# A change to a kernel

A Trainium2 kernel in raw Bass. Each change is traced through the code before it is run; then its result is given, and at the end why.

## The inputs

From the reference program:

~~~python
D_MODEL = 1024
BATCH = 1
SEQ = 256
DEPTH = 2
CHUNK = 64
N_MIXERS = 2
N_ATTN_LAYERS = (DEPTH + 1) // 2
N_REC_LAYERS = DEPTH // 2
N_HEADS = 16
HEAD_DIM = D_MODEL // N_HEADS
LEFT_CHUNKS = 8
BAND_CHUNKS = LEFT_CHUNKS + 1
BAND = BAND_CHUNKS * CHUNK
MAX_REL_DIST = 128
N_REL = 2 * MAX_REL_DIST + 1
NEG_INF = -1e30
D_RNN = D_MODEL
N_RG_BLOCKS = 8
RG_BLOCK = D_RNN // N_RG_BLOCKS
CONV_WIDTH = 4
RG_C = 8.0
D_FF = 4 * D_MODEL
RMS_EPS = 1e-6
DEPTH_2 = 1
HEAD_DIM_2 = 64
ATTN_WIDTH = D_MODEL // 2
N_ATTN_HEADS = ATTN_WIDTH // HEAD_DIM_2
N_KV_HEADS = 2
KV_WIDTH = N_KV_HEADS * HEAD_DIM_2
WINDOW = 128
BLOCK = 128
ROPE_THETA = 500000.0
ROTARY_DIM = HEAD_DIM_2 // 4
POOL_WINDOWS = (2, 4, 8, 16)
N_POOL_GROUPS = len(POOL_WINDOWS)
POOL_WIDTH = D_MODEL // 2
POOL_GROUP_WIDTH = POOL_WIDTH // N_POOL_GROUPS
MIX_WIDTH = ATTN_WIDTH + POOL_WIDTH
IN_WIDTH = ATTN_WIDTH + 2 * KV_WIDTH + POOL_WIDTH
D_FF_2 = 2816
EPS = 1e-6
_drawn_inputs = setup_inputs
def setup_inputs(seed=0):
    out = dict(first_inputs(seed))
    for name, value in second_inputs(seed + 1).items():
        if name != "x":
            out[name + "_2"] = value
    return out
def setup_inputs(seed=0):
    import zlib
    import numpy as np
    out = dict(_drawn_inputs(seed))
    spreads = {}
    factors = {'rec_b_ga': 28.226,
     'rec_b_gx': 8.0,
     'rec_b_o': 4.418,
     'sink_logits_2': 30.501,
     'ffn2_norm_2': 3.067}
    for name, (base, spread) in spreads.items():
        noise = np.random.default_rng([zlib.crc32(name.encode()), seed]).standard_normal(out[name].shape)
        drawn = base * np.exp(spread * noise) if base else spread * noise
        out[name] = jnp.asarray(drawn.astype(out[name].dtype))
    for name, factor in factors.items():
        out[name] = (out[name] * factor).astype(out[name].dtype)
    return out
~~~

## The kernel

This version passes the check below. Parts that the changes do not touch are left out, as marked.

~~~python
from dataclasses import dataclass, field
import numpy as np
import concourse.bass as bass
from concourse import mybir
F32 = mybir.dt.float32
F32R = mybir.dt.float32r
BF16 = mybir.dt.bfloat16
ACT = mybir.ActivationFunctionType
ALU = mybir.AluOpType
P = 128
S = 256
T = S // P
D = 1024
KB = D // P
EPS = 1e-6
HD = 64
QSCALE = HD ** -0.5
N_HEADS, CHUNK, MAX_REL = 16, 64, 128
CONV = 4
D_FF, D_FF_2 = 4096, 2816
# ... lines 21 to 26 stand in the diff
PIECE = 2048
RING = 3
RAW = 6
LOOK = RING - 1
# ... lines 31 to 34 left out
L0, M0, L1, M1, F1, X2, F2 = range(7)
# ... lines 36 to 52 left out
N_V, N_QK, N_WO = 0, 4, 12
FM0 = Ffn(M0, 16, 1, 16, 0)
N_REC, N_RO = 48, 56
FM1 = Ffn(M1, 60, 1, 16, 16)
FF1 = Ffn(F1, 92, 2, 11, 32)
N_MIX, N_OUT = 125, 130
FF2 = Ffn(F2, 134, 2, 11, 43)
TOTAL = 167
G_NU2 = 32
def bcast(ap, *dims):
    return bass.AP(tensor=ap.tensor, offset=ap.offset, ap=[list(ap.ap[0])] + [list(d) for d in dims])
def pair(ap):
    return ap.rearrange("p (b s) -> p b s", b=2)
def r32(ap):
    return ap.bitcast(F32)
def build(nc, A, out):
# ... lines 69 to 71 left out
    w_hi = [sb(f"w_hi{i}", [P, PIECE], F32R) for i in range(RING)]
    w_lo = [sb(f"w_lo{i}", [P, PIECE], F32R) for i in range(RING)]
    h = sb("h", [P, T, D])
    xT_hi, xT_lo = sb("xT_hi", [P, KB, S], F32R), sb("xT_lo", [P, KB, S], F32R)
    z_hi, z_lo = sb("z_hi", [P, 3, 2 * S], F32R), sb("z_lo", [P, 3, 2 * S], F32R)
    rms = sb("rms", [P, S])
    ident, ones = sb("ident", [P, P]), sb("ones", [P, S])
    zeros = sb("zeros", [P, P], BF16)
    diag = sb("diag", [P, T, P])
    rstd, rstd2, var = sb("rstd", [P, T]), sb("rstd2", [P, T]), sb("var", [P, T])
# ... lines 82 to 88 left out
    pool_w = sb("pool_w", [P, PG, P])
    tiny = sb("tiny", [P, 6, 4])
    sink = sb("sink", [P, HEADS_2])
    vbuf = sb("v", [P, T, D])
    work_bytes = 47 * 1024
    work = nc.alloc_sbuf_tensor("work", [P, work_bytes // 4], F32)
    bank = [nc.alloc_psum_tensor(f"bank{i}", [P, 512], F32)[:, :] for i in range(8)]
    acc = [[bank[0], bank[1]], [bank[2], bank[3]]]
    def at(kib, *shape):
        n, o = int(np.prod(shape)), int(kib * 256)
        assert (o + n) * 4 <= work_bytes, (kib, shape)
        v = work[:, o:o + n]
        if len(shape) == 1:
            return v
        names = "abcd"[:len(shape)]
        return v.rearrange(f"p ({' '.join(names)}) -> p {' '.join(names)}", **dict(zip(names, shape)))
# ... lines 105 to 107 left out
    def col(name, k):
        return cols[:, col_at[name] + k:col_at[name] + k + 1]
    def vec(name, i=0):
        return cols[:, col_at[name] + i * KB:col_at[name] + (i + 1) * KB]
    sem = nc.alloc_semaphore
    landed = [sem(f"landed{i}") for i in range(RAW)]
    hi_done, lo_done, used = sem("hi_done"), sem("lo_done"), sem("used")
# ... lines 115 to 123 stand in the diff
    acc_done, h_added, ss_done = sem("acc_done"), sem("h_added"), sem("ss_done")
    turned, xhi_done, xlo_done = sem("turned"), sem("xhi_done"), sem("xlo_done")
    ss_both, var_done, rstd_done, diag_done, spread_done, rms_done = (sem(n) for n in (
        "ss_both", "var_done", "rstd_done", "diag_done", "spread_done", "rms_done"))
    hn_done, hn_ss, hn_var, hn_rstd, rstd_both = (sem(n) for n in ("hn_done", "hn_ss", "hn_var", "hn_rstd", "rstd_both"))
    v_closed, last_closed = sem("v_closed"), sem("last_closed")
    z_t, z_f, zhi_done, zlo_done = sem("z_t"), sem("z_f"), sem("zhi_done"), sem("zlo_done")
    z_g, z_s = sem("z_g"), sem("z_s")
    sp_step, sp_exp, er_near, er_far, bias_done, v_done, qk_left = (sem(n) for n in (
        "sp_step", "sp_exp", "er_near", "er_far", "bias_done", "v_done", "qk_left"))
    oT_turned, mix_hi, mix_lo = sem("oT_turned"), sem("mix_hi"), sem("mix_lo")
    conv_pad, x_left, y_left, conv_first, conv_tap, gates_done, r_done, ig_done, nt_done, bx_done = (sem(n) for n in (
        "conv_pad", "x_left", "y_left", "conv_first", "conv_tap", "gates_done", "r_done", "ig_done", "nt_done",
        "bx_done"))
# ... lines 138 to 146 stand in the diff
        "last_h", "last_ss", "last_sum", "last_var", "last_root", "last_r", "last_hn", "last_left", "last_right"))
    def u_src(w, c):
        return w.rearrange("(k p) c -> p k c", p=P)[:, :, c:c + 2 * P]
    def d_src(w, r):
        return w[r:r + 2 * P, :].rearrange("(k p) c -> p k c", p=P)
    def ffn_pieces(ups, down, pairs):
        order = [u_src(w, 0) for w in ups]
        for p in range(1, pairs):
# ... lines 155 to 162 stand in the diff
    pieces += ffn_pieces([A["w1"][0]], A["w2"][0], FM0.pairs)
    pieces += [u_src(A["w_in"], m * 2 * P) for m in range(8)]
# ... lines 165 to 171 stand in the diff
    vec_rows = at(0, 2, P)
# ... lines 173 to 179 stand in the diff
    gains = [vec("norm_mix0"), vec("norm_mlp0"), vec("norm_mix1"), vec("norm_mlp1"), gg, vec("mix_norm"),
             vec("ffn2_norm")]
    acc_scale = [None, 1.0, 1.0, 1.0, 1.0, 0.5, 1.0]
    tmp = [at(0, 2 * S), at(2, 2 * S), at(4, 2 * S)]
    table, er = at(4, FAR + 1), at(5.5, ER)
    sp = [at(7 + i / 16, KB) for i in range(6)]
    qT, kT, bias = at(24, KB, S), at(32, KB, S), at(8, N_HEADS, S)
    er_dram = nc.dram_tensor("er_scratch", [N_HEADS, ER], F32, kind="Internal").ap()
    BP = S + CONV - 1
    xb, xc, rr, nt = at(4, KB, BP), at(13, KB, S), at(21, KB, S), at(29, KB, S)
# ... lines 190 to 199 stand in the diff
    mx, nm, sm, rc, sd, es = (tiny[:, i, :] for i in range(6))
    class Heads:
        def __init__(self, name, pairs, widths, q, k, v, masks, pt, pp, sinks):
            self.pairs, self.widths, self.q, self.k, self.v, self.masks = pairs, widths, q, k, v, masks
# ... lines 204 to 206 left out
            self.tiles = [(t, kt) for t in range(T) for kt in range(widths[t] // P)]
            self.qkhi, self.qklo, self.s, self.tm, self.nm, self.ex, self.tr, self.pt0, self.pt1, self.pv, self.rc, \
                self.oo = (sem(f"{name}_{k}") for k in ("qkhi", "qklo", "s", "tm", "nm", "ex", "tr", "pt0", "pt1",
# ... lines 210 to 215 stand in the diff
               [at(3, 384), at(4.5, 384)], [at(0, 384), at(1.5, 384)], False)
    a2 = Heads("a2", HEADS_2 // 2, [S, S], q2, k2, v2, lambda j, hd, t: mask2[:, t, :],
               [at(34, 2 * S), at(44, 2 * S)], [at(0, 2 * S), at(2, 2 * S)], True)
# ... lines 219 to 222 left out
    def two(ap):
        return bcast(ap, [0, 2], [1, S])
    def row_bcast(a, n):
        return bass.AP(tensor=a.tensor, offset=a.offset, ap=[[0, P], [1, n]])
    def sync(e):
        for t in range(T):
            e.dma_start(h[:, t, :], A["x"][t * P:(t + 1) * P, :]).then_inc(x_in[t], 16)
        for n, src in enumerate(pieces):
            if n >= RAW:
                e.wait_ge(lo_done, n - RAW + 1)
            dst = raw[n % RAW].rearrange("p (k c) -> p k c", k=src.shape[1])
            e.dma_start(dst, src).then_inc(landed[n % RAW], 16)
# ... lines 235 to 242 left out
    def scalar(e):
        def hi(n):
            e.wait_ge(landed[n % RAW], 16 * (n // RAW + 1))
            if n >= RING:
                e.wait_ge(used, n - RING + 1)
            e.activation(w_hi[n % RING], raw[n % RAW], ACT.Copy).then_inc(hi_done, 1)
# ... lines 249 to 260 left out
        def turn(j, later):
            for t in range(T):
                square(j, 0, t)
            for k in range(4):
                x_hi(j, k)
            hi(later)
            for t in range(T):
                square(j, 1, t)
            for k in range(4, KB):
                x_hi(j, k)
# ... lines 271 to 305 left out
        def split_qk(a, j):
            for x, xh in ((a.q, qk_home(j)[0][0]), (a.k, qk_home(j)[0][1])):
                if j >= 2:
                    e.wait_ge(a.s, 2 * j - 2)
                e.activation(xh, x[:, j, :], ACT.Copy).then_inc(a.qkhi, 1)
# ... lines 311 to 321 left out
        def copy_turned(a, j):
            n = len(a.tiles) * P
            e.wait_ge(a.tr, 2 * j + 2)
            if j:
                e.wait_ge(a.pv, j)
            e.activation(a.pt[1][:, 0:n], bank[7][:, 0:n], ACT.Copy).then_inc(a.pt1, 1)
        def heads_to_xT(slot, dst, k):
            e.wait_ge(oT_turned, k + 1)
            e.activation(xT_hi[:, 2 * slot:2 * slot + 2, :], pair(dst), ACT.Copy).then_inc(mix_hi, 1)
# ... lines 331 to 341 left out
        for half in range(2):
# ... lines 343 to 395 left out
        def mixed(p):
# ... lines 397 to 400 left out
            for n in (2 * p, 2 * p + 1):
# ... lines 402 to 404 left out
                else:
                    e.wait_ge(used, N_REC + 8)
                e.activation(xT_hi[:, n, :], xc[:, n, :], ACT.Copy).then_inc(mix_hi, 1)
# ... lines 408 to 413 left out
        for n in range(KB):
            e.activation(rr[:, n, :], rr[:, n, :], ACT.Exp, scale=spn[:, n:n + 1]).then_inc(a_done, 1)
# ... lines 416 to 423 left out
        for n in (N_RO + 2, N_RO + 3, N_RO + 4):
            hi(n)
        turn(M1, N_RO + 3 + LOOK)
        feed_forward(FM1)
# ... lines 428 to 469 stand in the diff
        feed_forward(FF2)
        for t in range(T):
            for half in range(2):
                i = 2 * t + half
# ... lines 474 to 480 left out
            e.activation(res[:, t, 0:HALF], hn[:, t, 0:HALF], ACT.Copy,
                         scale=rstd[:, t:t + 1]).then_inc(last_left, 1)
    def vector(e):
        def lo(n):
            e.wait_ge(hi_done, n + 1)
            e.tensor_tensor(w_lo[n % RING], raw[n % RAW], r32(w_hi[n % RING]), ALU.subtract).then_inc(lo_done, 1)
        def add(j, n_next, half, t):
            here = slice(half * HALF, (half + 1) * HALF)
            if (half, t) == (1, 1):
                e.wait_ge(used, n_next)
# ... lines 491 to 523 left out
        def spread(j):
            e.wait_ge(spread_done, j + 1)
            e.tensor_copy(rms, bank[7][:, 0:S]).then_inc(rms_done, 1)
# ... lines 527 to 596 left out
        def split_qk(a, j):
            (q_hi, k_hi), (q_lo, k_lo) = qk_home(j)
            for i, (x, xh, xl) in enumerate(((a.q, q_hi, q_lo), (a.k, k_hi, k_lo))):
                e.wait_ge(a.qkhi, 2 * j + i + 1)
                e.tensor_tensor(xl, x[:, j, :], r32(xh), ALU.subtract).then_inc(a.qklo, 1)
        def mask_and_max(a, j, hd):
# ... lines 603 to 611 left out
            if a.sinks:
                mine = sink[:, 2 * j + hd:2 * j + hd + 1]
# ... lines 614 to 618 left out
            if j:
                e.wait_ge(a.ex, 2 * j + hd - 1)
            e.tensor_scalar(nm[:, c], mx[:, c], -1.0, None, ALU.mult).then_inc(a.nm, 1)
        def recips(a, j):
            e.wait_ge(a.ex, 2 * j + 2)
            if a.sinks:
                e.wait_ge(a.es, j + 1)
                e.tensor_tensor(sm, sm, es, ALU.add).then_inc(a.sa, 1)
                e.wait_ge(a.sa, j + 1)
            if j:
                e.wait_ge(a.oo, j)
            e.reciprocal(rc, sm).then_inc(a.rc, 1)
        def copy_turned(a, j):
            n = len(a.tiles) * P
            e.wait_ge(a.tr, 2 * j + 1)
            if j:
                e.wait_ge(a.pv, j)
            e.tensor_copy(a.pt[0][:, 0:n], bank[7][:, 0:n]).then_inc(a.pt0, 1)
        def store_o(a, j):
            e.wait_ge(a.pv, j + 1)
            e.wait_ge(a.rc, j + 1)
# ... lines 640 to 646 stand in the diff
            e.wait_ge(mix_hi, k + 1)
            e.tensor_tensor(xT_lo[:, here, :], pair(dst), r32(xT_hi[:, here, :]), ALU.subtract).then_inc(mix_lo, 1)
        def sp0():
# ... lines 650 to 685 left out
        def beside(a, j, first_waits=()):
            if j:
                recips(a, j - 1)
                copy_turned(a, j - 1)
            for hd in range(2):
                mask_and_max(a, j, hd)
# ... lines 692 to 828 left out
        turn(F1, FF1.n0)
        feed_forward(FF1)
        turn(X2, N_MIX)
        def mix_leave(m, dst, scale=1.0):
# ... lines 833 to 919 stand in the diff
        for t in range(T):
            for half in range(2):
                if (t, half) == (1, 1):
                    e.wait_ge(used, TOTAL)
                else:
                    e.wait_ge(last_closed, 2 * t + half if t else 1)
                here = slice(half * HALF, (half + 1) * HALF)
                e.scalar_tensor_tensor(out=h[:, t, here], in0=acc[t][half], scalar=0.5, in1=h[:, t, here],
                                       op0=ALU.mult, op1=ALU.add).then_inc(last_h, 1)
                e.wait_ge(last_h, 2 * t + half + 1)
# ... lines 930 to 935 left out
            e.tensor_tensor(v, ssq[:, 2 * t:2 * t + 1], ssq[:, 2 * t + 1:2 * t + 2], ALU.add).then_inc(last_sum, 1)
            e.wait_ge(last_sum, t + 1)
            e.tensor_scalar(v, v, 1.0 / D, EPS, ALU.mult, ALU.add).then_inc(last_var, 1)
            e.wait_ge(last_root, t + 1)
            e.reciprocal(rstd[:, t:t + 1], root[:, t:t + 1]).then_inc(last_r, 1)
# ... lines 941 to 943 left out
    def gpsimd(e):
        def rstds(j):
            e.wait_ge(var_done, j + 1)
            e.tensor_tensor(rstd, var, minus_half, ALU.pow).then_inc(rstd_done, 1)
# ... lines 948 to 999 left out
        e.wait_ge(ss_done, 4 * L1 + 4)
        for t in range(T):
            e.tensor_tensor(h[:, t, :], h[:, t, :], bo, ALU.add).then_inc(h_bo, 1)
        rstds(M1)
        e.dma_start(nf, row_bcast(A["norm_final"], D)).then_inc(in_norm_final, 16)
# ... lines 1005 to 1032 stand in the diff
        def split(n):
            e.wait_ge(hi_done, n + 1)
            e.wait_ge(lo_done, n + 1)
        def u_block(n, k, dst):
            whi = w_hi[n % RING].rearrange("p (k c) -> p k c", k=KB)
            wlo = w_lo[n % RING].rearrange("p (k c) -> p k c", k=KB)
            for b in range(2):
                o, cut = dst[:, b * S:(b + 1) * S], slice(b * P, (b + 1) * P)
                e.matmul(o, whi[:, k, cut], xT_hi[:, k, :], start=(k == 0 and b == 0), stop=False,
                         skip_group_check=True)
                e.matmul(o, whi[:, k, cut], xT_lo[:, k, :], start=False, stop=False, skip_group_check=True)
                last = e.matmul(o, wlo[:, k, cut], xT_hi[:, k, :], start=False, stop=(k == KB - 1),
                                skip_group_check=True)
            return last
        def u_piece(n, dst, between=None):
            split(n)
            for k in range(KB):
                mm = u_block(n, k, dst)
                if k == KB - 1:
                    mm.then_inc(used, 1)
                if between and k in between:
                    between[k]()
        def d_part(n, lhs, t, kks, halves, first=False, last=False):
            whi = w_hi[n % RING].rearrange("p (k c) -> p k c", k=2)
            wlo = w_lo[n % RING].rearrange("p (k c) -> p k c", k=2)
            for kk in kks:
                xhi, xlo = lhs(kk, t)
                for x, ws in ((xhi, (whi, wlo)), (xlo, (whi,))):
                    for w in ws:
                        for half in halves:
                            mm = e.matmul(acc[t][half], x, w[:, kk, half * 512:(half + 1) * 512],
                                          start=(first and kk == 0 and x is xhi and w is whi),
                                          stop=(last and kk == 1 and x is xlo), skip_group_check=True)
            return mm
        def d_piece(n, lhs, first=False):
            split(n)
            d_part(n, lhs, 0, (0, 1), (0, 1), first)
            d_part(n, lhs, 1, (0, 1), (0, 1), first).then_inc(used, 1)
        def from_xT(i):
            return lambda kk, t: (xT_hi[:, 2 * i + kk, t * P:(t + 1) * P], xT_lo[:, 2 * i + kk, t * P:(t + 1) * P])
        def from_z(s):
            return lambda kk, t: (z_hi[:, s, kk * S + t * P:kk * S + (t + 1) * P],
                                  z_lo[:, s, kk * S + t * P:kk * S + (t + 1) * P])
        def turn(j, k):
            for t in range(T):
                if j:
                    e.wait_ge(h_added, 4 * (j - 1) + 2 * (k // 4) + t + 1)
                else:
                    e.wait_ge(x_in[t], 16)
                if t == 0 and k >= 4:
# ... lines 1083 to 1097 stand in the diff
            d_part(n1, lhs1, 1, (0, 1), (0, 1)).then_inc(used, 1)
            d_part(n2, lhs2, 1, (0, 1), (0,), last=True).then_inc(closed, 1)
            d_part(n2, lhs2, 1, (0, 1), (1,), last=True).then_inc(used, 1)
        def first_u_piece(j, n, dst):
            split(n)
            for k in range(KB):
                e.wait_ge(xlo_done, KB * j + k + 1)
                mm = u_block(n, k, dst)
# ... lines 1106 to 1108 left out
            mm.then_inc(used, 1)
        def spread(j):
            for t in range(T):
                e.wait_ge(diag_done, 2 * j + t + 1)
                sp_ = e.matmul(bank[7][:, t * P:(t + 1) * P], ones[:, 0:P], diag[:, t, :], start=True, stop=True)
            sp_.then_inc(spread_done, 1)
        def feed_forward(f, j_next):
# ... lines 1116 to 1138 left out
            one, two = ((f.down(x), from_z(x % f.bufs)) for x in (p - 1, p))
            z_ready(p - 1)
            split(one[0])
            if j_next is None:
                d_part(*one, 0, (0, 1), (0, 1))
                z_ready(p)
                split(two[0])
                d_part(*two, 0, (0, 1), (0, 1), last=True).then_inc(last_closed, 1)
                closing_tokens(one, two, last_closed)
            else:
# ... lines 1149 to 1155 stand in the diff
            for hd in range(2):
                r = slice(hd * HD, (hd + 1) * HD)
                if j:
                    e.wait_ge(a.tm, 4 * j + 2 * hd - 2)
                for t in range(T):
                    dst, w, tok = bank[4 + hd][:, a.cut(t)], a.widths[t], slice(t * P, (t + 1) * P)
                    e.matmul(dst, q_hi[r, tok], k_hi[r, 0:w], start=True, stop=False)
                    e.matmul(dst, q_hi[r, tok], k_lo[r, 0:w], start=False, stop=False)
                    mm = e.matmul(dst, q_lo[r, tok], k_hi[r, 0:w], start=False, stop=True)
                mm.then_inc(a.s, 1)
        def turn_weights(a, j, hd):
            e.wait_ge(a.ex, 2 * j + hd + 1)
            if hd:
                e.wait_ge(a.pt0, j + 1)
            elif j:
                e.wait_ge(a.pt1, j)
            for i, (t, kt) in enumerate(a.tiles):
                o = a.off[t] + kt * P
                tr = e.transpose(bank[7][:, i * P:(i + 1) * P], a.pp[hd][:, o:o + P], ident)
            tr.then_inc(a.tr, 1)
        def apply_weights(a, j):
            e.wait_ge(a.pt0, j + 1)
            e.wait_ge(a.pt1, j + 1)
            if j:
                e.wait_ge(a.oo, j)
            for hd in range(2):
# ... lines 1182 to 1190 stand in the diff
            for i in range(4):
                tr = e.transpose(dst[:, i * P:(i + 1) * P], a.o[:, 2 * m + i // 2, i % 2, :], ident)
            tr.then_inc(oT_turned, 1)
# ... lines 1194 to 1205 left out
        one, two = (N_V + 2, from_xT(2)), (N_V + 3, from_xT(3))
# ... lines 1207 to 1210 left out
        d_part(*two, 0, (0, 1), (0, 1), last=True).then_inc(v_closed, 1)
        closing_tokens(one, two, v_closed)
        spread(L0)
        def qk_piece(m, steps=()):
            n, dst = N_QK + m, bank[1 + m % 3]
# ... lines 1216 to 1253 left out
        e.wait_ge(mix_lo, 2)
        d_part(N_WO, from_xT(0), 1, (0, 1), (0, 1), True).then_inc(used, 1)
# ... lines 1256 to 1262 left out
        d_part(N_WO + 1, from_xT(1), 1, (0, 1), (0, 1)).then_inc(used, 1)
        e.wait_ge(mix_lo, 3)
        apply_weights(a1, 6)
        one, two = (N_WO + 2, from_xT(2)), (N_WO + 3, from_xT(3))
        split(N_WO + 2)
        d_part(*one, 0, (0, 1), (0,))
        turn_weights(a1, 7, 0)
        turn_weights(a1, 7, 1)
        d_part(*one, 1, (0, 1), (0,))
        apply_weights(a1, 7)
# ... lines 1273 to 1279 stand in the diff
            e.wait_ge(conv_tap, 3 * n + 3)
            if n >= 4:
                e.wait_ge(ig_done, n - 3)
            e.matmul(dst[:, 0:S], gate_w[:, 0, n, :], xc[:, n, :], start=True, stop=True)
            e.matmul(dst[:, S:2 * S], gate_w[:, 1, n, :], xc[:, n, :], start=True, stop=True).then_inc(gates_done, 1)
# ... lines 1285 to 1288 left out
        for m in range(2, 6):
            n, dst = N_REC + m, bank[[6, 4, 5, 6][m - 2]]
# ... lines 1291 to 1293 left out
            for k in range(KB):
                mm = u_block(n, k, dst)
                if k == KB - 1:
                    mm.then_inc(used, 1)
# ... lines 1298 to 1305 left out
        for k in range(KB):
            u_block(N_REC + 7, k, bank[4]).then_inc(xT_read if k < KB - 1 else used, 1)
        for i in range(2):
            e.wait_ge(mix_lo, 4 + 2 * i + 2)
            d_piece(N_RO + i, from_xT(i), first=(i == 0))
        one, two = (N_RO + 2, from_xT(2)), (N_RO + 3, from_xT(3))
        e.wait_ge(mix_lo, 4 + 6)
        split(N_RO + 2)
# ... lines 1314 to 1396 stand in the diff
        def _(e):
            sync(e)
        @block.scalar
# ... lines 1400 to 1410 left out
def shape_constants():
# ... lines 1412 to 1415 left out
    rope = np.zeros((P, 2, S), f)
# ... lines 1417 to 1424 left out
    mats = np.zeros((P, 5, P), f)
    for a in range(2):
        s = slice(a * HD, (a + 1) * HD)
        mats[s, 0, s] = rot
        for g in range(KV_2):
            mats[g * HD:(g + 1) * HD, 1 + 2 * g, s] = np.eye(HD, dtype=f)
            mats[g * HD:(g + 1) * HD, 2 + 2 * g, s] = rot
    qpos = np.arange(T)[None, :, None] * P + np.arange(P)[:, None, None]
# ... lines 1433 to 1444 stand in the diff
    def flat(name, *shape):
        return np.ascontiguousarray(inputs[name]).reshape(shape)
    nm, nl = inputs["norm_mix"], inputs["norm_mlp"]
# ... lines 1448 to 1468 left out
    A = {k: nc.dram_tensor(f"in_{k}", a.shape, F32, kind="ExternalInput").ap() for k, a in arrays.items()}
# ... lines 1470 to 1473 left out
~~~

## The check

Each version is built for the chip and then run in the instruction-level simulator with its race detector on. The run must end, and the outputs must be finite and agree with the reference within bounds. A version can fail by a data race, a semaphore race, a deadlock, NaN or inf, wrong values, a read of memory that it has not written, or a refusal by the build. The simulator fills memory that was never written with NaN and refuses most reads of bytes that still belong to an earlier tile. The race detector takes semaphore waits and drains, with what follows from them, as order. Queue order serves between TensorE's matmuls and transposes, except in the row-tile case below; on another engine it does not order a compute instruction's write after an earlier compute instruction's read, whatever the distance. It also counts as data races, when nothing orders them, two engines on one PSUM bank and 32-partition quadrant, reads included; two matmuls from different row tiles of one tiling mode into one bank and quadrant; and two Pool instructions in which different Q7 cores both read or both write the same 16 partitions, the cores being counted from each operand's start partition. A wait on an engine's compute instruction covers its earlier compute instructions. Most reads of SBUF or PSUM bytes last written under another tensor's name are refused, padding included.

## Change 1, to the kernel above

~~~diff
--- before.py
+++ after.py
@@ -21,6 +21,7 @@
 HEADS_2, KV_2, WINDOW, ROT, THETA = 8, 2, 128, 16, 500000.0
 POOL_WINDOWS = (2, 4, 8, 16)
 PG = len(POOL_WINDOWS)
+BAND0 = P - max(POOL_WINDOWS) // 2
 NEG = -1e30
 ER, FAR = 384, 2 * MAX_REL
 TERMS = 9
@@ -115,9 +116,9 @@
     x_in = [sem(f"x_in{t}") for t in range(T)]
     vec_in = [sem(f"vec_in{g}") for g in range(2)]
     in_rel, in_bias, in_gate_a, in_gate_x, in_pool_w, in_sink, in_b_o, in_norm_final, in_norm_last, \
-        in_rope, in_mats, in_mask2, in_inv = (sem(f"in_{n}") for n in (
+        in_rope, in_mats, in_mask2, in_pool_m = (sem(f"in_{n}") for n in (
             "rel", "bias", "gate_a", "gate_x", "pool_w", "sink", "b_o", "norm_final", "norm_last", "rope", "mats",
-            "mask2", "inv"))
+            "mask2", "pool_m"))
     er_out, out_done = sem("er_out"), sem("out_done")
     consts = sem("consts")
     vec_turned, cols_done = sem("vec_turned"), sem("cols_done")
@@ -138,9 +139,8 @@
     a_done, sq_done, m_done, mult_done, b_dve, b_pool, hs_done, y_done, o_done, xT_read, h_bo = (sem(n) for n in (
         "a_done", "sq_done", "m_done", "mult_done", "b_dve", "b_pool", "hs_done", "y_done", "o_done", "xT_read",
         "h_bo"))
-    mix_left, csum_zero, cs_scan, cs_tail, d_done, e_done, mean_done, pool_done, k_rot, v_turned, v2_done = (
-        sem(n) for n in ("mix_left", "csum_zero", "cs_scan", "cs_tail", "d_done", "e_done", "mean_done", "pool_done",
-                         "k_rot", "v_turned", "v2_done"))
+    mix_left, pc_closed, pc_left, pool_d, d_left, k_rot, v_turned, v2_done = (sem(n) for n in (
+        "mix_left", "pc_closed", "pc_left", "pool_d", "d_left", "k_rot", "v_turned", "v2_done"))
     kc_done, k2_done, qcos_done, q_rot, qsin_done, q2_done, pool_y = (sem(n) for n in (
         "kc_done", "k2_done", "qcos_done", "q_rot", "qsin_done", "q2_done", "pool_y"))
     last_h, last_ss, last_sum, last_var, last_root, last_r, last_hn, last_left, last_right = (sem(n) for n in (
@@ -155,8 +155,9 @@
             order += [u_src(w, p * 2 * P) for w in ups]
             order.append(d_src(down, (p - 1) * 2 * P))
         return order + [d_src(down, (pairs - 1) * 2 * P)]
-    MIX_COL = [512, 0, 768, 256, 1024]
-    OUT_ROW = [2, 0, 3, 1]
+    def pool_src(i):
+        return A["w_in2"][i * 4 * P:(i + 1) * 4 * P, 768:1280].rearrange("(k p) c -> p k c", p=P)
+    OUT_ROW = [2, 3, 0, 1]
     pieces = [d_src(A["w_qkv"][:, 2 * D:3 * D], i * 2 * P) for i in range(4)]
     pieces += [u_src(A["w_qkv"], m % 2 * D + m // 2 * 2 * P) for m in range(8)]
     pieces += [d_src(A["w_o"], i * 2 * P) for i in range(4)]
@@ -165,7 +166,7 @@
     pieces += [d_src(A["rec_w_o"], i * 2 * P) for i in range(4)]
     pieces += ffn_pieces([A["w1"][1]], A["w2"][1], FM1.pairs)
     pieces += ffn_pieces([A["f1_gate"], A["f1_up"]], A["f1_down"], FF1.pairs)
-    pieces += [u_src(A["w_in2"], c) for c in MIX_COL]
+    pieces += [u_src(A["w_in2"], 512), u_src(A["w_in2"], 0), pool_src(0), pool_src(1), u_src(A["w_in2"], 256)]
     pieces += [d_src(A["w_out"], i * 2 * P) for i in OUT_ROW]
     pieces += ffn_pieces([A["f2_gate"], A["f2_up"]], A["f2_down"], FF2.pairs)
     assert len(pieces) == TOTAL
@@ -173,7 +174,7 @@
     VEC_ROWS = [P, ncols - P]
     junk = at(0, 2 * T, HALF)
     turn_banks = [[bank[i] for i in {L0: (5, 6, 7, 4), X2: (6, 7, 4, 5)}.get(j, (6, 7, 0, 2))] for j in range(7)]
-    MIX_BANK = [0, 2, 3, 1, 2]
+    MIX_BANK = {0: 0, 1: 2, 4: 0}
     a_ = vec("a_param")
     spp, spn, gg = extra[:, 0:KB], extra[:, KB:2 * KB], extra[:, 2 * KB:3 * KB]
     conv_bias = extra[:, 3 * KB:]
@@ -190,10 +191,12 @@
     ig, sq = [at(37 + i, S) for i in range(2)], [at(39 + i, S) for i in range(2)]
     bo = at(41, D)
     nf = at(8, D)
-    q2, k2, v2 = at(24, 4, S), at(28, 4, S), vbuf.rearrange("p t (a b) -> p t a b", a=2)[:, :, 0, :]
+    q2, k2, v2 = at(24, 4, S), at(28, 4, S), vbuf[:, :, 0:P]
     cs_t, mats, mask2 = at(18, 2, S), at(20, 5, P), at(32, T, S)
-    pc, csums, dd = at(4, PG, S), [at(8, S + 17), at(22.5, S + 17)], [at(i, S) for i in (10, 11, 12, 13)]
-    inv, kv = at(36, PG, 2, S), at(12, 2 * S)
+    pcT, dT, pool_m = at(4, T, 4 * P), at(8, PG, S), at(36, T, PG, S)
+    kv = at(12, 2 * S)
+    pc_bank, d_bank, y_bank = [bank[1], bank[3]], [bank[1], bank[3]], [bank[2], bank[1]]
+    k_bank, rot_bank = [bank[4], bank[0]], [bank[6], bank[5]]
     qf, tq = at(14, 2 * S), at(16, 2 * S)
     cos, sin = cs_t[:, 0, :], cs_t[:, 1, :]
     res, hn = at(16, T, D), at(24, T, D)
@@ -210,6 +213,11 @@
                                                        "pv", "rc", "o"))
             if sinks:
                 self.sd, self.es, self.sa = (sem(f"{name}_{k}") for k in ("sd", "es", "sa"))
+        def values(self, j, hd):
+            if self.sinks:
+                g = (2 * j + hd) // (HEADS_2 // KV_2)
+                return slice(g * HD, (g + 1) * HD), 0
+            return slice(j * P, (j + 1) * P), hd * HD
         def cut(self, t):
             return slice(self.off[t], self.off[t] + self.widths[t])
     a1 = Heads("a1", KB, [P, S], qT, kT, vbuf, lambda j, hd, t: bias[:, 2 * j + hd, 0:[P, S][t]][:, ::-1],
@@ -428,42 +436,54 @@
         turn(F1, FF1.n0 - 1 + LOOK)
         feed_forward(FF1)
         turn(X2, N_MIX - 1 + LOOK)
-        hi(N_MIX + LOOK)
+        def pc_leave(t):
+            if t == 0:
+                e.wait_ge(pc_closed, 1)
+            else:
+                e.wait_ge(used, N_MIX + 4)
+            e.activation(pcT[:, t, :], pc_bank[t], ACT.Copy, scale=rstd[:, t:t + 1]).then_inc(pc_left, 1)
+        def d_leave(p):
+            e.wait_ge(pool_d, p + 1)
+            e.activation(dT[:, 2 * p:2 * p + 2, :], pair(d_bank[p]), ACT.Copy).then_inc(d_left, 1)
+        def pool_split(p, homes):
+            e.wait_ge(pool_y, 2 * p + 2)
+            if p:
+                e.wait_ge(used, N_MIX + 5)
+            for i in range(2):
+                e.activation(homes[i], y_bank[p][:, i * S:(i + 1) * S], ACT.Copy,
+                             scale=col("pool_scale", 2 * p + i)).then_inc(mix_hi, 1)
+        hi(N_MIX + 2)
+        hi(N_MIX + 3)
         e.wait_ge(v_turned, 2)
         for t in range(T):
-            for g in range(KV_2):
-                e.activation(v2[:, t, g * 4 * HD:(g + 1) * 4 * HD].rearrange("p (r d) -> p r d", d=HD),
-                             bcast(bank[7][:, t * P + g * HD:t * P + (g + 1) * HD], [0, 4], [1, HD]),
-                             ACT.Copy).then_inc(v2_done, 1)
-        hi(N_MIX + 1 + LOOK)
-        hi(N_MIX + 2 + LOOK)
+            e.activation(v2[:, t, :], bank[7][:, t * P:(t + 1) * P], ACT.Copy).then_inc(v2_done, 1)
+        hi(N_MIX + 4)
         e.wait_ge(q2_done, 1)
         split_qk(a2, 0)
         split_qk(a2, 1)
-        hi(N_MIX + 3 + LOOK)
+        hi(N_OUT)
         exps(a2, 0)
-        hi(N_MIX + 4 + LOOK)
+        e.wait_ge(rstd_done, X2 + 1)
+        pc_leave(0)
+        pc_leave(1)
         copy_turned(a2, 0)
         exps(a2, 1)
-        def pool_split(p):
-            e.wait_ge(pool_y, 2 * p + 2)
-            e.wait_ge(used, N_MIX + 5)
-            for g in (2 * p, 2 * p + 1):
-                src = bank[3 if p == 0 else 5][:, (g % 2) * S:(g % 2 + 1) * S]
-                e.activation(xT_hi[:, g + 2 * p, :], src, ACT.Copy, scale=col("pool_scale", g)).then_inc(mix_hi, 1)
-        pool_split(0)
+        hi(N_OUT + 1)
+        d_leave(0)
+        d_leave(1)
+        pool_split(0, [z_hi[:, 2, i * S:(i + 1) * S] for i in range(2)])
+        pool_split(1, [xT_hi[:, 2 + i, :] for i in range(2)])
+        copy_turned(a2, 1)
+        hi(N_OUT + 2)
         e.wait_ge(q2_done, 2)
         split_qk(a2, 2)
         split_qk(a2, 3)
-        hi(N_OUT + LOOK)
-        copy_turned(a2, 1)
+        heads_to_xT(2, bank[6], 4)
         exps(a2, 2)
-        heads_to_xT(1, bank[6], 4)
-        hi(N_OUT + 1 + LOOK)
+        hi(N_OUT + 3)
         copy_turned(a2, 2)
         exps(a2, 3)
-        pool_split(1)
-        hi(N_OUT + 2 + LOOK)
+        hi(FF2.n0)
         copy_turned(a2, 3)
         heads_to_xT(3, bank[4], 5)
         turn(F2, N_OUT + 3 + LOOK)
@@ -640,7 +660,7 @@
             e.wait_ge(a.qklo, 2 * j + 2)
             e.tensor_tensor(a.o[:, j, :, :].rearrange("p t (h d) -> p h t d", h=2),
                             bass.AP(tensor=bank[6].tensor, offset=bank[6].offset,
-                                    ap=[list(bank[6].ap[0]), [2 * P + HD, 2], [P, 2], [1, HD]]),
+                                    ap=[list(bank[6].ap[0]), [2 * P + a.values(j, 1)[1], 2], [P, 2], [1, HD]]),
                             bcast(rc, [2, 2], [1, 2], [0, HD]), ALU.mult).then_inc(a.oo, 1)
         def heads_to_xT(slot, dst, k):
             here = slice(2 * slot, 2 * slot + 2)
@@ -833,87 +853,80 @@
             e.wait_ge(used, N_MIX + m + 1)
             e.scalar_tensor_tensor(out=dst, in0=pair(bank[MIX_BANK[m]]), scalar=scale, in1=rms_pair(), op0=ALU.mult,
                                    op1=ALU.mult).then_inc(mix_left, 1)
-        def sums(g):
-            csum = csums[g % 2]
-            e.wait_ge(mix_left, 3 + g // 2 * 2)
-            if g < 2:
-                e.wait_ge(csum_zero, g + 1)
-            else:
-                e.wait_ge(d_done, 2 * (g - 2) + 2)
-            e.tensor_tensor_scan(csum[:, 9:9 + S], ones, pc[:, g, :], 0.0, ALU.mult, ALU.add).then_inc(cs_scan, 1)
-            e.wait_ge(cs_scan, g + 1)
-            e.tensor_copy(csum[:, 9 + S:17 + S], bcast(csum[:, 8 + S:9 + S], [0, 8])).then_inc(cs_tail, 1)
         def rope_q(i):
-            e.wait_ge(mix_left, 2 + 2 * i)
+            e.wait_ge(mix_left, 2 + i)
             e.tensor_tensor(q2[:, 2 * i:2 * i + 2, :], pair(qf), two(cos), ALU.mult).then_inc(qcos_done, 1)
             e.wait_ge(q_rot, i + 1)
-            e.tensor_tensor(pair(tq), pair(bank[0]), two(sin), ALU.mult).then_inc(qsin_done, 1)
+            e.wait_ge(k2_done, i + 1)
+            e.tensor_tensor(pair(tq), pair(rot_bank[i]), two(sin), ALU.mult).then_inc(qsin_done, 1)
             e.wait_ge(qcos_done, i + 1)
             e.wait_ge(qsin_done, i + 1)
             e.tensor_tensor(q2[:, 2 * i:2 * i + 2, :], q2[:, 2 * i:2 * i + 2, :], pair(tq),
                             ALU.add).then_inc(q2_done, 1)
-        def pool_split(p, first_hi):
-            e.wait_ge(mix_hi, first_hi + 2)
-            for g in (2 * p, 2 * p + 1):
-                src = bank[3 if p == 0 else 5][:, (g % 2) * S:(g % 2 + 1) * S]
-                e.scalar_tensor_tensor(out=xT_lo[:, g + 2 * p, :], in0=src, scalar=col("pool_scale", g),
-                                       in1=r32(xT_hi[:, g + 2 * p, :]), op0=ALU.mult,
+        def rope_k(g):
+            e.wait_ge(k_rot, g + 1)
+            if g:
+                e.wait_ge(q2_done, 1)
+            e.tensor_tensor(tq[:, 0:S], k_bank[g][:, 0:S], cos, ALU.mult).then_inc(kc_done, 1)
+            e.tensor_tensor(tq[:, S:2 * S], k_bank[g][:, S:2 * S], sin, ALU.mult).then_inc(kc_done, 1)
+            e.wait_ge(kc_done, 2 * g + 2)
+            e.tensor_tensor(k2[:, 2 * g:2 * g + 2, :], two(tq[:, 0:S]), two(tq[:, S:2 * S]),
+                            ALU.add).then_inc(k2_done, 1)
+        def pool_split(p, homes, highs):
+            e.wait_ge(mix_hi, 12 + 2 * p + 2)
+            for i in range(2):
+                e.scalar_tensor_tensor(out=homes[i], in0=y_bank[p][:, i * S:(i + 1) * S],
+                                       scalar=col("pool_scale", 2 * p + i), in1=r32(highs[i]), op0=ALU.mult,
                                        op1=ALU.subtract).then_inc(mix_lo, 1)
-        lo(N_MIX + LOOK)
+        def masks(j):
+            for hd in range(2):
+                mask_and_max(a2, j, hd)
+        lo(N_MIX + 2)
         spread(X2)
         e.wait_ge(rms_done, X2 + 1)
         e.wait_ge(ss_done, 4 * X2 + 4)
         mix_leave(0, pair(kv))
+        lo(N_MIX + 3)
         e.wait_ge(in_rope, 16)
-        for g in range(KV_2):
-            e.wait_ge(k_rot, g + 1)
-            if g:
-                e.wait_ge(k2_done, g)
-            e.tensor_tensor(tq[:, 0:S], bank[4 + g][:, 0:S], cos, ALU.mult).then_inc(kc_done, 1)
-            e.tensor_tensor(tq[:, S:2 * S], bank[4 + g][:, S:2 * S], sin, ALU.mult).then_inc(kc_done, 1)
-            e.wait_ge(kc_done, 2 * g + 2)
-            e.tensor_tensor(k2[:, 2 * g:2 * g + 2, :], two(tq[:, 0:S]), two(tq[:, S:2 * S]),
-                            ALU.add).then_inc(k2_done, 1)
-        lo(N_MIX + 1 + LOOK)
+        rope_k(0)
         mix_leave(1, pair(qf), QSCALE)
         rope_q(0)
-        lo(N_MIX + 2 + LOOK)
-        mix_leave(2, pc[:, 0:2, :])
-        sums(0)
-        sums(1)
-        e.wait_ge(v2_done, 4)
+        split_qk(a2, 0)
+        lo(N_MIX + 4)
         e.wait_ge(in_mask2, 16)
         e.wait_ge(in_sink, 16)
-        split_qk(a2, 0)
-        beside(a2, 0)
+        masks(0)
         split_qk(a2, 1)
-        lo(N_MIX + 3 + LOOK)
-        e.wait_ge(q2_done, 1)
-        e.wait_ge(qsin_done, 1)
-        mix_leave(3, pair(qf), QSCALE)
-        beside(a2, 1)
+        rope_k(1)
+        recips(a2, 0)
+        copy_turned(a2, 0)
+        masks(1)
+        store_o(a2, 0)
+        lo(N_OUT)
+        lo(N_OUT + 1)
+        recips(a2, 1)
+        copy_turned(a2, 1)
+        pool_split(0, *([zz[:, 2, i * S:(i + 1) * S] for i in range(2)] for zz in (z_lo, z_hi)))
+        e.wait_ge(q_rot, 1)
+        mix_leave(4, pair(qf), QSCALE)
+        pool_split(1, *([xx[:, 2 + i, :] for i in range(2)] for xx in (xT_lo, xT_hi)))
         rope_q(1)
-        pool_split(0, 12)
-        store_o(a2, 0)
-        mix_leave(4, pc[:, 2:4, :])
-        sums(2)
-        sums(3)
         split_qk(a2, 2)
-        beside(a2, 2)
+        store_o(a2, 1)
         split_qk(a2, 3)
-        lo(N_MIX + 4 + LOOK)
-        lo(N_OUT + LOOK)
-        store_o(a2, 1)
-        heads_to_xT(1, bank[6], 14)
-        beside(a2, 3)
-        lo(N_OUT + 1 + LOOK)
+        lo(N_OUT + 2)
+        masks(2)
+        heads_to_xT(2, bank[6], 16)
+        recips(a2, 2)
+        copy_turned(a2, 2)
+        masks(3)
         store_o(a2, 2)
-        pool_split(1, 15)
-        lo(N_OUT + 2 + LOOK)
         recips(a2, 3)
         copy_turned(a2, 3)
+        lo(N_OUT + 3)
         store_o(a2, 3)
         heads_to_xT(3, bank[4], 17)
+        lo(FF2.n0)
         turn(F2, FF2.n0)
         feed_forward(FF2)
         e.wait_ge(in_norm_last, 16)
@@ -1005,28 +1018,11 @@
         rstds(F1)
         e.wait_ge(hn_var, 1)
         e.tensor_tensor(rstd2, var, minus_half, ALU.pow).then_inc(hn_rstd, 1)
-        rstds(X2)
         e.dma_start(cs_t, A["rope"]).then_inc(in_rope, 16)
         e.dma_start(mats, A["mats"]).then_inc(in_mats, 16)
         e.dma_start(mask2, A["mask2"]).then_inc(in_mask2, 16)
-        e.dma_start(inv.rearrange("p g w s -> p (g w s)"), row_bcast(A["inv"], PG * 2 * S)).then_inc(in_inv, 16)
-        e.wait_ge(ss_done, 4 * X2 + 4)
-        for i in range(2):
-            e.memset(csums[i][:, 0:9], 0.0).then_inc(csum_zero, 1)
-        e.wait_ge(v_turned, 2)
-        e.wait_ge(in_inv, 16)
-        for g in range(PG):
-            half, csum, d = POOL_WINDOWS[g] // 2, csums[g % 2], dd[2 * (g % 2):2 * (g % 2) + 2]
-            e.wait_ge(cs_tail, g + 1)
-            for i in range(2):
-                lo_, hi_ = 8 - half + i, 8 + half + i
-                e.tensor_tensor(d[i], csum[:, hi_:hi_ + S], csum[:, lo_:lo_ + S], ALU.subtract).then_inc(d_done, 1)
-                e.wait_ge(d_done, 2 * g + i + 1)
-                e.tensor_tensor(d[i], d[i], inv[:, g, i, :], ALU.mult).then_inc(e_done, 1)
-            e.wait_ge(e_done, 2 * g + 2)
-            e.tensor_tensor(d[0], d[0], d[1], ALU.add).then_inc(mean_done, 1)
-            e.wait_ge(mean_done, g + 1)
-            e.tensor_tensor(pc[:, g, :], d[0], pc[:, g, :], ALU.subtract).then_inc(pool_done, 1)
+        e.dma_start(pool_m, A["pool_m"]).then_inc(in_pool_m, 16)
+        rstds(X2)
         rstds(F2)
         e.dma_start(nf, row_bcast(A["norm_last"], D)).then_inc(in_norm_last, 16)
     def tensor(e):
@@ -1083,15 +1079,19 @@
                     e.wait_ge(xlo_done, KB * j + k - 3)
                 tr = e.transpose(turn_banks[j][k % 4][:, t * P:(t + 1) * P], h[:, t, k * P:(k + 1) * P], ident)
             tr.then_inc(turned, 1)
-        def closing(one, two, j):
-            (n1, lhs1), (n2, lhs2) = one, two
+        def closing(two, j, rest=None):
+            n2, lhs2 = two
             split(n2)
             for t in range(T):
                 d_part(n2, lhs2, t, (0, 1), (0,), last=True).then_inc(acc_done, 1)
-            d_part(n1, lhs1, 1, (0, 1), (1,)).then_inc(used, 1)
-            for k in range(4):
-                turn(j, k)
+            if rest:
+                rest()
+                for k in range(4):
+                    turn(j, k)
             d_part(n2, lhs2, 0, (0, 1), (1,), last=True).then_inc(acc_done, 1)
+            if not rest:
+                for k in range(4):
+                    turn(j, k)
             d_part(n2, lhs2, 1, (0, 1), (1,), last=True).then_inc(used, 1)
         def closing_tokens(one, two, closed):
             (n1, lhs1), (n2, lhs2) = one, two
@@ -1149,7 +1149,7 @@
                 for t, half in ((0, 0), (1, 0), (0, 1)):
                     d_part(*one, t, (0, 1), (half,))
                 z_ready(p)
-                closing(one, two, j_next)
+                closing(two, j_next, lambda: d_part(*one, 1, (0, 1), (1,)).then_inc(used, 1))
         def scores(a, j):
             (q_hi, k_hi), (q_lo, k_lo) = qk_home(j)
             e.wait_ge(a.qklo, 2 * j + 2)
@@ -1182,9 +1182,10 @@
                 for t in range(T):
                     mine = [(i, kt) for i, (tt, kt) in enumerate(a.tiles) if tt == t]
                     for m, (i, kt) in enumerate(mine):
-                        mm = e.matmul(bank[6][:, (2 * hd + t) * P:(2 * hd + t + 1) * P],
-                                      a.pt[hd][:, i * P:(i + 1) * P], a.v[:, kt, j * P:(j + 1) * P],
-                                      start=(m == 0), stop=(m == len(mine) - 1))
+                        cols_ = a.values(j, hd)[0]
+                        o = (2 * hd + t) * P
+                        mm = e.matmul(bank[6][:, o:o + cols_.stop - cols_.start], a.pt[hd][:, i * P:(i + 1) * P],
+                                      a.v[:, kt, cols_], start=(m == 0), stop=(m == len(mine) - 1))
             mm.then_inc(a.pv, 1)
         def heads_to_xT(a, m, dst):
             e.wait_ge(a.oo, 2 * m + 2)
@@ -1273,7 +1274,7 @@
         d_part(*one, 0, (0, 1), (1,))
         heads_to_xT(a1, 3, bank[4])
         e.wait_ge(mix_lo, 4)
-        closing(one, two, M0)
+        closing(two, M0, lambda: d_part(*one, 1, (0, 1), (1,)).then_inc(used, 1))
         feed_forward(FM0, L1)
         def gates(n):
             dst = bank[n % 4]
@@ -1314,83 +1315,107 @@
         for t, half in ((0, 0), (1, 0), (0, 1)):
             d_part(*one, t, (0, 1), (half,))
         e.wait_ge(mix_lo, 4 + 8)
-        closing(one, two, M1)
+        closing(two, M1, lambda: d_part(*one, 1, (0, 1), (1,)).then_inc(used, 1))
         feed_forward(FM1, F1)
         feed_forward(FF1, X2)
-        def mix_piece(m, between):
-            if m >= 3:
-                e.wait_ge(mix_left, m - 2)
-            u_piece(N_MIX + m, bank[MIX_BANK[m]], between)
+        def pc_part(i, t, kks):
+            n = N_MIX + 2 + i
+            whi = w_hi[n % RING].rearrange("p (k c) -> p k c", k=4)
+            wlo = w_lo[n % RING].rearrange("p (k c) -> p k c", k=4)
+            tok = slice(t * P, (t + 1) * P)
+            for kk in kks:
+                k = 4 * i + kk
+                e.matmul(pc_bank[t], xT_hi[:, k, tok], whi[:, kk, :], start=(k == 0), stop=False, skip_group_check=True)
+                e.matmul(pc_bank[t], xT_hi[:, k, tok], wlo[:, kk, :], start=False, stop=False, skip_group_check=True)
+                mm = e.matmul(pc_bank[t], xT_lo[:, k, tok], whi[:, kk, :], start=False, stop=(k == KB - 1),
+                              skip_group_check=True)
+            return mm
         def turn_kv():
             e.wait_ge(mix_left, 1)
             e.wait_ge(in_mats, 16)
             for g in range(KV_2):
-                e.matmul(bank[4 + g][:, 0:S], mats[:, 1 + 2 * g, :], kv[:, 0:S], start=True, stop=True)
-                e.matmul(bank[4 + g][:, S:2 * S], mats[:, 2 + 2 * g, :], kv[:, 0:S], start=True,
+                e.matmul(k_bank[g][:, 0:S], mats[:, 1 + 2 * g, :], kv[:, 0:S], start=True, stop=True)
+                e.matmul(k_bank[g][:, S:2 * S], mats[:, 2 + 2 * g, :], kv[:, 0:S], start=True,
                          stop=True).then_inc(k_rot, 1)
             e.wait_ge(rms_done, X2 + 1)
             for t in range(T):
                 e.transpose(bank[7][:, t * P:(t + 1) * P], kv[:, S + t * P:S + (t + 1) * P], ident).then_inc(
                     v_turned, 1)
         def rot_q(i):
-            e.wait_ge(mix_left, 2 + 2 * i)
-            e.wait_ge(k2_done, 2)
+            e.wait_ge(mix_left, 2 + i)
             if i:
-                e.wait_ge(qsin_done, 1)
-            e.matmul(bank[0], mats[:, 0, :], qf, start=True, stop=True).then_inc(q_rot, 1)
-        def pool_products(p, dst):
+                e.wait_ge(a2.tm, 8)
+            e.matmul(rot_bank[i], mats[:, 0, :], qf, start=True, stop=True).then_inc(q_rot, 1)
+        def pool_means(p):
+            e.wait_ge(in_pool_m, 16)
+            e.wait_ge(pc_left, 2)
+            for i in range(2):
+                g = 2 * p + i
+                e.matmul(d_bank[p][:, i * S:(i + 1) * S], pcT[:, 0, g * P:(g + 1) * P], pool_m[:, 0, g, :], start=True,
+                         stop=False, skip_group_check=True)
+                mm = e.matmul(d_bank[p][:, i * S + BAND0:(i + 1) * S], pcT[:, 1, g * P:(g + 1) * P],
+                              pool_m[:, 1, g, BAND0:], start=False, stop=True, skip_group_check=True)
+            mm.then_inc(pool_d, 1)
+        def pool_products(p):
             e.wait_ge(in_pool_w, 16)
-            for g in (2 * p, 2 * p + 1):
-                e.wait_ge(pool_done, g + 1)
-                e.matmul(dst[:, (g % 2) * S:(g % 2 + 1) * S], pool_w[:, g, :], pc[:, g, :], start=True,
+            e.wait_ge(d_left, p + 1)
+            for i in range(2):
+                e.matmul(y_bank[p][:, i * S:(i + 1) * S], pool_w[:, 2 * p + i, :], dT[:, 2 * p + i, :], start=True,
                          stop=True).then_inc(pool_y, 1)
         first_u_piece(X2, N_MIX, bank[MIX_BANK[0]])
-        mix_piece(1, {2: lambda: spread(X2), 6: turn_kv})
-        mix_piece(2, {4: lambda: rot_q(0)})
-        mix_piece(3, {4: lambda: scores(a2, 0)})
-        def late_products():
-            rot_q(1)
-            e.wait_ge(v2_done, 4)
-            apply_weights(a2, 0)
-            e.wait_ge(mix_left, 3)
-            pool_products(0, bank[3])
-        e.wait_ge(v2_done, 4)
-        mix_piece(4, {0: lambda: turn_weights(a2, 0, 0), 3: lambda: scores(a2, 1),
-                      4: lambda: turn_weights(a2, 0, 1), 6: late_products})
-        turn_weights(a2, 1, 0)
+        u_piece(N_MIX + 1, bank[MIX_BANK[1]], {2: lambda: spread(X2), 6: turn_kv})
+        split(N_MIX + 2)
+        pc_part(0, 0, (0, 1))
+        rot_q(0)
+        pc_part(0, 0, (2, 3))
+        pc_part(0, 1, range(4)).then_inc(used, 1)
+        scores(a2, 0)
+        split(N_MIX + 3)
+        pc_part(1, 0, range(4)).then_inc(pc_closed, 1)
+        pc_part(1, 1, (0, 1))
+        e.wait_ge(v2_done, 2)
+        turn_weights(a2, 0, 0)
+        pc_part(1, 1, (2, 3)).then_inc(used, 1)
+        turn_weights(a2, 0, 1)
+        scores(a2, 1)
+        e.wait_ge(k2_done, 2)
+        u_piece(N_MIX + 4, bank[MIX_BANK[4]], {
+            1: lambda: apply_weights(a2, 0), 3: lambda: pool_means(0), 4: lambda: pool_means(1),
+            5: lambda: turn_weights(a2, 1, 0), 6: lambda: pool_products(0), 7: lambda: pool_products(1)})
+        turn_weights(a2, 1, 1)
         e.wait_ge(mix_lo, 14)
-        e.wait_ge(mix_left, 5)
-        e.wait_ge(qsin_done, 2)
-        out_n = N_OUT
-        split(out_n)
-        d_part(out_n, from_xT(0), 0, (0, 1), (0, 1), True)
+        e.wait_ge(mix_left, 3)
+        e.wait_ge(d_left, 2)
+        split(N_OUT)
+        d_part(N_OUT, from_z(2), 0, (0, 1), (0,), True)
+        rot_q(1)
+        d_part(N_OUT, from_z(2), 1, (0, 1), (0,), True)
+        apply_weights(a2, 1)
+        d_part(N_OUT, from_z(2), 1, (0, 1), (1,), True)
+        e.wait_ge(mix_lo, 16)
+        d_part(N_OUT, from_z(2), 0, (0, 1), (1,), True).then_inc(used, 1)
         scores(a2, 2)
-        turn_weights(a2, 1, 1)
-        d_part(out_n, from_xT(0), 1, (0, 1), (0, 1), True).then_inc(used, 1)
-        apply_weights(a2, 1)
         heads_to_xT(a2, 0, bank[6])
+        split(N_OUT + 1)
+        d_part(N_OUT + 1, from_xT(1), 0, (0, 1), (0, 1))
         turn_weights(a2, 2, 0)
-        e.wait_ge(mix_lo, 15)
-        split(out_n + 1)
-        d_part(out_n + 1, from_xT(1), 0, (0, 1), (0, 1))
         scores(a2, 3)
         turn_weights(a2, 2, 1)
-        d_part(out_n + 1, from_xT(1), 1, (0, 1), (0, 1)).then_inc(used, 1)
+        d_part(N_OUT + 1, from_xT(1), 1, (0, 1), (0, 1)).then_inc(used, 1)
+        e.wait_ge(mix_lo, 17)
         apply_weights(a2, 2)
-        e.wait_ge(a2.tm, 16)
-        pool_products(1, bank[5])
-        one, two = (out_n + 2, from_xT(2)), (out_n + 3, from_xT(3))
-        e.wait_ge(mix_lo, 17)
-        split(out_n + 2)
+        one, two = (N_OUT + 2, from_xT(2)), (N_OUT + 3, from_xT(3))
+        split(N_OUT + 2)
         d_part(*one, 0, (0, 1), (0,))
         turn_weights(a2, 3, 0)
+        d_part(*one, 1, (0, 1), (0,))
         turn_weights(a2, 3, 1)
-        d_part(*one, 1, (0, 1), (0,))
+        d_part(*one, 0, (0, 1), (1,))
         apply_weights(a2, 3)
-        d_part(*one, 0, (0, 1), (1,))
+        d_part(*one, 1, (0, 1), (1,)).then_inc(used, 1)
         heads_to_xT(a2, 1, bank[4])
         e.wait_ge(mix_lo, 18)
-        closing(one, two, F2)
+        closing(two, F2)
         feed_forward(FF2, None)
     with nc.Block() as block:
         @block.sync
@@ -1433,12 +1458,15 @@
     kpos = np.arange(S)[None, None, :]
     mask = np.where(np.abs(qpos - kpos) <= WINDOW, 0.0, NEG).astype(f)
     t = np.arange(S)
-    inv = np.zeros((PG, 2, S), f)
+    pool_m = np.zeros((PG, S, S), f)
+    s = np.arange(S)[:, None]
     for g, w in enumerate(POOL_WINDOWS):
         for i in range(2):
             lo, hi = np.clip(t - w // 2 + i, 0, S), np.clip(t + w // 2 + i, 0, S)
-            inv[g, i] = 0.5 / (hi - lo)
-    return {"rope": rope, "mats": mats, "mask2": mask, "inv": inv}
+            pool_m[g] += np.where((s >= lo) & (s < hi), 0.5 / (hi - lo), 0.0).astype(f)
+        pool_m[g] -= np.eye(S, dtype=f)
+    pool_m = np.ascontiguousarray(pool_m.reshape(PG, T, P, S).transpose(2, 1, 0, 3))
+    return {"rope": rope, "mats": mats, "mask2": mask, "pool_m": pool_m}
 def kernel(**inputs):
     import concourse.bacc as bacc
     from concourse.bass_utils import run_bass_kernel_spmd
~~~

### Trace

1. Hunks in diff order.
- `BAND0 = P - 16//2 = 120`.
- Semaphores: `in_inv` becomes `in_pool_m`; the `csum` family becomes `pc_closed, pc_left, pool_d, d_left`.
- Pieces: `pool_src` (4 K-blocks by 512 columns); `OUT_ROW = [2, 3, 0, 1]`; new order in `pieces`.
- `MIX_BANK = {0: 0, 1: 2, 4: 0}`.
- Layout: `v2 = vbuf[:, :, 0:P]`, `pcT` 4–8 KiB, `dT` 8–12, `pool_m` 36–44; new bank lists.
- `Heads.values`, used in `store_o` and `apply_weights`.
- Scalar, vector, gpsimd and tensor programs of stage X2 rewritten; `closing` takes `rest`.
- `shape_constants` builds `pool_m`.

2. Arithmetic of the pool. Is the band right? For w=16, i=1, the sources are s in [t-7, t+9), so s=128 first enters at t=120; `BAND0` is 120 and the tile 1 matmul covers columns 120..255. Tile 0 covers all 256 with `start=True`, tile 1 adds. The second group's start clears the bank's written bits, but the first group (i=0) has already received both its matmuls, and data is not cleared, which is the PSUM rule in the Trainium skill. `0.5 / (hi - lo)` summed over i, minus the identity, equals the old mean minus value. `pool_m` transposed to (P, T, PG, S) matches its tile. Closed.

3. Pieces. `pool_src(i)` has `shape[1]` 4, so raw becomes 4 by 512 = 2048; `pc_part` uses k=4 and `xT_hi[:, 4*i+kk]`. Columns 768:1280 cover old 768 and 1024. Tokens lie on partitions, so `scale=rstd[:, t:t+1]` stands for the broadcast `rms`; `rstd_done, X2 + 1` is waited. Row block 2 (512) takes pool groups 0,1 from z slot 2; 3 takes groups 2,3 from xT slots 2,3; 0,1 take attention from slots 4..7. `heads_to_xT(2...)` and `(3...)` fill those. Closed.

4. Values. For a2, hd step is 2P+0 and width 64: column (2hd+t)*128, as `apply_weights` writes. For a1, `2*P + HD`, width 128, as before. Pairs 0,1 use g=0, pairs 2,3 g=1. `v2` is written by two scalar copies, and the tensor waits `v2_done` 2. Closed.

5. Ring. Scalar hi: N_MIX+2,3,4, N_OUT, +1,+2,+3, 134, then 135 in `turn(F2)`. Vector lo: the same first eight. Example: `hi(N_MIX+3)` waits `used` N_MIX+1; `hi(FF2.n0)` waits 132, given by piece N_OUT+1. Each piece gives `used` once: N_MIX+2 in `pc_part(0, 1...)`, N_MIX+3 in `pc_part(1, 1, (2, 3))`, N_OUT at its (t0, half 1) part, N_OUT+2 at its (t1, half 1) part, N_OUT+3 in `closing`. Sum stays 134. Closed.

6. Banks, early part. `N_MIX` fills bank 0, read by `mix_leave(0)`; `k_bank[1]` is bank 0 too, and `turn_kv` waits `mix_left` 1. Piece 4 refills bank 0 after `k2_done` 2. `pc_bank` 1 and 3 were acc halves 1; the half 1 transposes wait `h_added`, and `first_u_piece` waits all `xlo_done`. `rot_q(0)` writes bank 6, whose transposed data was consumed under those waits. Scores on bank 4 wait `qklo` 2, issued after vector `rope_k(0)`. Bank 7: v transposes wait `rms_done`, `turn_weights(a2, 0, 0)` follows `v2_done`.

7. Banks, later part. Could tensor overwrite bank 1 while scalar reads? `pool_means` waits `pc_left` 2; `pool_products(1)` into bank 1 waits `d_left` 2; acc[0][1] on bank 1 waits `mix_lo` 16. Bank 2: mix 1, y 0, then acc[1][0] after `mix_lo` 14. Bank 3: acc[1][1] after `d_left` 2. Bank 0: acc[0][0] after `mix_left` 3. Bank 5: `rot_q(1)` waits `a2.tm` 8; scores(2) wait `qklo` 6, after vector's `rope_q(1)`. Bank 6: rot, pv 0 after `pt0`, pv 1 after `oo` 1, head transposes after `oo` 2, pv 2 after `mix_lo` 17. No gap.

8. Vector hazards, where queue order does not protect a write after a read. `tq`: `rope_q(0)` waits `k2_done` 1; `rope_k(1)` waits `q2_done` 1; `rope_q(1)` waits `k2_done` 2. `qf` rewritten by `mix_leave(4)`: `qcos_done` 1 was waited within `rope_q(0)` and `q_rot` 1 is waited just before. Closed.

9. Counts of `mix_hi`/`mix_lo`: 12 before, pool 14 and 16, heads 17 and 18. Vector waits 14, 16, 17, 18; tensor the same. Agree.

10. Deadlock, by walking. Scalar's `pc_leave(0)` needs `pc_closed`, after scores(0); scores(0) needs split_qk(0), which precedes. `pc_leave(1)` needs `used` N_MIX+4, after `turn_weights(a2,0,0)`, needing `ex` 1 from the earlier `exps(a2, 0)`. `turn_weights(0,1)` needs vector `copy_turned(0)`, reached after masks(0), split 1, `rope_k(1)`, `recips(0)` (ex 2). `pool_means` at k=3 needs `pc_left` 2, already passable. `turn_weights(1,0)` needs ex 3, from masks(1) and scores(1). `d_leave` follows exps(1) and `hi(N_OUT+1)`; products then run. `turn_weights(1,1)` needs `pt0` 2; vector gets there after `store_o(0)` (pv 1 at k=1). `rot_q(1)` precedes `apply_weights(1)`, and vector asks q_rot 2 before pv 2. Scores(2) need split_qk(2) and masks(1), the latter already waited by `rot_q(1)`; `heads_to_xT(a2,0)` needs oo 2 from `store_o(1)`. Scalar's head copy precedes exps(2), and vector's `recips(2)` follows. `turn_weights(3,1)` needs `pt0` 4, after `store_o(2)` (pv 3). `split` of N_OUT+3 needs `lo(N_OUT+3)`, before `store_o(3)`. No cycle in printed waits.

11. `closing(two, F2)`: acc_done in order (0,0), (1,0), (0,1); transposes follow with `h_added` waits, using banks 0 and 2 only after both half 0 adds. Bank 6 and 7 were released through oo 4 and `pt0`/`pt1` 4. With `rest` the order is the old one. Closed.

12. Memory. `pcT` 4–8 overlaps `junk` 0–8; the squares feed `ss_done`, var and `rstd_done`, which `pc_leave` waits. `dT` overlaps `nf`; the reload follows `rstds(F2)`. z slot 2: `split_qk` waits `a.s, 2 * j - 2`, which suggests two homes, but `qk_home` is left out. `xT` slots 2,3 wait `used` N_MIX+5.

13. The gpsimd DMAs now precede `rstds(X2)`: could they hit live FF1 data? Regions are 18–22.5, 32–34, 36–44. Printed `tmp` is 0–6, `junk` 0–8, `nf` 8–12, and `hn` 24–32. The recurrent buffers were finished before `hn_var`, which gpsimd waits. The old `inv` held 36–44 as well. No printed conflict; the vector lines of the F1 turn are left out.

14. The riskiest access is bank 1 in four successive roles (pc, d, y, accumulator); `e.wait_ge(mix_lo, 16)` closes the last handover, `pc_left` and `d_left` the earlier ones. The left-out `qk_home` and F1 lines leave some doubt. The forecast is a pass.

Verdict before the run: it passes the check (chance of passing: 82 in 100).

### Result

The version passed the check. It also gave the right result on a Trainium2 chip.

## Why change 1 passed

A near version failed with a data race:

~~~text
PsumBankConflict: PSUM bank conflict (core 0): DVE READ(bank2) and the earlier Activation READ(bank2) both use PSUM bank 2, partitions 0-31, and nothing orders them: the earlier instruction is Activation instruction #407 and engine DVE is only synchronized with Activation instructions through #406.
Prior Instruction I-1350 : ACT Activation out=[dt.float32r@z_hi_set+1280:[[1536, 128], [1, 256]]] in=[dt.float32@bank2_set+256:[[512, 128], [1, 256]], 0, dt.float32@cols_set+145:[[148, 128], [1, 1]], 0] func=ActivationFunctionType.Copy  update:S[mix_hi]++1
[cut]
~~~

From that version to this one:

~~~diff
--- before.py
+++ after.py
@@ -874,6 +874,6 @@
                             ALU.add).then_inc(k2_done, 1)
         def pool_split(p, homes, highs):
+            e.wait_ge(mix_hi, 12 + 2 * p + 2)
             for i in range(2):
-                e.wait_ge(mix_hi, 12 + 2 * p + i + 1)
                 e.scalar_tensor_tensor(out=homes[i], in0=y_bank[p][:, i * S:(i + 1) * S],
                                        scalar=col("pool_scale", 2 * p + i), in1=r32(highs[i]), op0=ALU.mult,
~~~

PSUM access between engines is ordered per bank and quadrant, not per column. The PSUM page of the Trainium skill lists ScalarE read with VectorE read among the pairs that collide, disjoint columns included, and the message applies the same rule.

`pool_split` runs on both engines over `y_bank[p]`, bank 2 for p=0 and bank 1 for p=1. Scalar reads both halves and raises `mix_hi` once for each. Vector's `e.wait_ge(mix_hi, 12 + 2 * p + 2)` stands before its loop, so it waits for 14, or 16, and both scalar reads are over before vector's first read.

The near version waited inside the loop with `12 + 2 * p + i + 1`. For p=0, i=0 that is 13, which covers only scalar's first copy. The message fits: the unordered instruction #407 reads `bank2_set+256` and writes `z_hi_set+1280`, which is 2*512+256, the i=1 half; vector was synchronized through #406. The vector access is likely the i=0 read of the other half, since its line is cut. The data dependence alone was satisfied there; the bank was not. The p=1 pair on bank 1 had the same gap by the code, 15 against 16 (not run). The near version on a chip: not run.

The trace in hindsight. Step 9 came nearest to the deciding place: it recounted pool 14 and 16 and found that vector's waits agree, which is the count that keeps the two engines apart. It treated this as bookkeeping, though, and no step asked whether scalar and vector read one y bank at once; steps 7 and 14 followed bank 1 and bank 2 only through handovers between tensor and their readers. Steps 12 and 13 rested partly on left-out lines: `qk_home`, and the vector lines of the F1 turn. The pass settles those doubts for the simulator, and the chip run gave the right result.

To carry over. When two engines each read halves of one PSUM bank, check that the later one waits for the other's last read of that bank and quadrant, not merely for the half whose result it consumes.
